# A change to a kernel

A Trainium2 kernel in raw Bass for eight cores. Each change is traced through the code before it is run; then its result is given, and at the end why.

## The inputs

From the reference program:

~~~python
D_MODEL = 1024
BATCH = 2
SEQ = 16384
DEPTH = 4
DEC_BATCH = 8
DEC_SEQ = 32
PAST_LEN = 4096
CHUNK = 64
D_MIX = D_MODEL
D_A = D_MIX // 2
N_A_HEADS = 4
A_HEAD_DIM = D_A // N_A_HEADS
GMLP_CHUNK = 128
D_B = D_MIX // 4
POOL_WINDOWS = (2, 4, 8, 16)
N_POOL_GROUPS = len(POOL_WINDOWS)
POOL_GROUP = D_B // N_POOL_GROUPS
POOL_HIST = max(POOL_WINDOWS) - 1
D_C = D_MIX - D_A - D_B
CONV_W = 3
CONV_HIST = CONV_W - 1
D_IN = 2 * D_A + D_B + 3 * D_C
D_FF = 11 * D_MODEL // 4
EPS = 1e-6
kernel_name = 'hybrid_stream_gmlp_pool_shortconv'
def setup_inputs(seed: int = 0) -> dict:
    key = jax.random.key(seed)
    ks = jax.random.split(key, 24)
    f32 = jnp.float32
    nrm = lambda k, s, sc: jax.random.normal(k, s, f32) * sc
    return {
        'x_prompt': nrm(ks[0], (BATCH, SEQ, D_MODEL), 1.0),
        'x_sample': nrm(ks[1], (DEC_BATCH, DEC_SEQ, D_MODEL), 1.0),
        'state_pool': nrm(ks[2], (DEPTH, DEC_BATCH, POOL_HIST, D_B), 1.0),
        'state_conv': nrm(ks[3], (DEPTH, DEC_BATCH, CONV_HIST, D_C), 1.0),
        'state_ffn_conv': nrm(ks[4], (DEPTH, DEC_BATCH, CONV_HIST, 2 * D_FF), 1.0),
        'norm1_g': 1.0 + nrm(ks[5], (DEPTH, D_MODEL), 0.02),
        'w_in': nrm(ks[6], (DEPTH, D_MODEL, D_IN), D_MODEL ** -0.5),
        'w_s': nrm(ks[7], (DEPTH, N_A_HEADS, GMLP_CHUNK, GMLP_CHUNK), 0.5 * GMLP_CHUNK ** -0.5),
        'b_s': 1.0 + nrm(ks[8], (DEPTH, N_A_HEADS, GMLP_CHUNK), 0.1),
        'w_pool': nrm(ks[9], (DEPTH, N_POOL_GROUPS, POOL_GROUP, POOL_GROUP), POOL_GROUP ** -0.5),
        'pool_scale': 1.0 + nrm(ks[10], (DEPTH, D_B), 0.1),
        'w_conv': nrm(ks[11], (DEPTH, CONV_W, D_C), CONV_W ** -0.5),
        'w_out': nrm(ks[12], (DEPTH, D_MIX, D_MODEL), D_MIX ** -0.5),
        'norm2_g': 1.0 + nrm(ks[13], (DEPTH, D_MODEL), 0.02),
        'w_up': nrm(ks[14], (DEPTH, D_MODEL, 2 * D_FF), D_MODEL ** -0.5),
        'w_fconv': nrm(ks[15], (DEPTH, CONV_W, 2 * D_FF), CONV_W ** -0.5),
        'b_fconv': nrm(ks[16], (DEPTH, 2 * D_FF), 0.02),
        'w_down': nrm(ks[17], (DEPTH, D_FF, D_MODEL), D_FF ** -0.5),
        'final_g': 1.0 + nrm(ks[18], (D_MODEL,), 0.02),
    }
~~~

## The kernel

This version passes the check below. Parts that the changes do not touch are left out, as marked.

~~~python
import numpy as np
import concourse.bass as bass
import concourse.mybir as mybir
from concourse.bass_utils import run_bass_kernel_spmd
F32 = mybir.dt.float32
BF16 = mybir.dt.bfloat16
F16 = mybir.dt.float16
ALU = mybir.AluOpType
AF = mybir.ActivationFunctionType
D = 1024
KC = 8
DEPTH = 4
DFF = 2816
NJ = 22
NCH = 44
EPS = 1e-6
SAMP = 32
MAIN = 4096
SHIFT = 18
HALO = 384
GAP = 2
PX = 14
NTOK = HALO + MAIN + SHIFT
NOUT = MAIN + SHIFT
TAIL0 = HALO + MAIN
NSLOT = 8
SLOT = KC * 256
SQW = 484
YQW = 450
NF = 2
FW = 484
LC = SHIFT + GAP + SAMP
BSW = 128 + LC
O_G1 = 0
O_G2 = O_G1 + DEPTH * KC
O_FG = O_G2 + DEPTH * KC
O_PSC = O_FG + KC
O_WCV = O_PSC + DEPTH * 2
O_WF = O_WCV + DEPTH * 2 * 3
O_BF = O_WF + DEPTH * NCH * 3
O_INVW = O_BF + DEPTH * NCH
O_INVC = O_INVW + 2
O_FLAG = O_INVC + 32
O_EPS = O_FLAG + 1
O_M01 = O_EPS + 1
NCST = O_M01 + 2
class Tile:
    def __init__(self, idx, tok0, T, cut, last, out=None):
        self.idx = idx
# ... lines 50 to 67 left out
    def units(self, start, cut):
        return [(0, start, cut), (1, cut, self.T)]
    def nranges(self, l, ui):
        c0, c1 = (self.V[l], self.cin[l]) if ui == 0 else (self.cin[l], self.T)
        if c1 - c0 <= 512:
            return [(c0, c1)]
        return [(96, c1), (c0, 96)]
def make_tiles():
    ts = [Tile(0, 0, 1024, (576, 640, 704, 704), False, out=(128, 256, 384, 384))]
    for i in range(1, 4):
        ts.append(Tile(i, 1024 + 896 * (i - 1), 896, (448,) * DEPTH, False))
    t0 = 1024 + 896 * 3
    ts.append(Tile(4, t0, NTOK - t0 + GAP + SAMP, (410,) * DEPTH, True))
    return ts
class Count:
    def __init__(self, step=1):
        self.handle, self.step, self.n, self.at, self.was = None, step, 0, {}, {}
    def inc(self, *key):
        self.n += self.step
        self.at[key] = self.n
        return self.handle, self.step
    def also(self, *key):
        self.at[key] = self.n
    def again(self, handle):
        self.handle, self.n, self.was, self.at = handle, 0, self.at, {}
class Queue:
    def __init__(self, e):
        self.e = e
        self.seen = {}
    def wait_ge(self, count, *key):
        if count.handle is None:
            return
        v = count.was[key]
        if self.seen.get(count, 0) < v:
            self.seen[count] = v
            self.e.wait_ge(count.handle, v)
class Rehearsal:
    def __getitem__(self, ix):
        return self
    def matmul(self, *a, **k):
        return self
    def activation(self, *a, **k):
        return self
    def scalar_tensor_tensor(self, *a, **k):
        return self
    def tensor_tensor(self, *a, **k):
        return self
    def tensor_scalar(self, *a, **k):
        return self
    def tensor_copy(self, *a, **k):
        return self
    def memset(self, *a, **k):
        return self
    def dma_start(self, *a, **k):
        return self
    def then_inc(self, *a):
        return self
class Cols:
    def __init__(self, ap, at):
        self.ap = ap
        self.at = at
    def __getitem__(self, ix):
        c, b = ix[-1], self.at[0]
        return self.ap[ix[:-1] + (slice(c.start - b, c.stop - b),)]
TILES = make_tiles()
NFRONT, NBACK = 4, 2
IN_ORDER = [(s, j) for s in range(3) for j in range(2)]
NP = NJ // 2
NG = 3
BLOCKS = 46
B_V, B_U, B_G, B_O, B_UP, B_DN = 3, 5, 7, 8, 12, 34
B_PL = B_DN + 3 * NG
SLOT_PAIRS = [(0, 4), (4, 8), (8, NP)]
DN_DONE = [(1, 0), (0, 0), (0, 1), (3, 0), (1, 1), (2, 0), (2, 1), (3, 1), (6, 0), (4, 0), (7, 0), (5, 0),
           (4, 1), (5, 1), (6, 1), (7, 1)]
T1_AT = {13: (0, 3), 14: (3, 6), 15: (6, 9), 16: (9, NP)}
def build():
    nc = bass.Bass("TRN2", target_bir_lowering=False)
    tiles = TILES
    TMAX = max(t.T for t in tiles)
    TW = max(t.T - t.base for t in tiles)
    T1 = max(t.T for t in tiles if t.idx % 2 == 1)
    NCHK = (TMAX + 127) // 128
    def din(name, shape):
        return nc.dram_tensor(name, list(shape), F32, kind="ExternalInput").ap()
    def dout(name, shape):
        return nc.dram_tensor(name, list(shape), F32, kind="ExternalOutput").ap()
# ... lines 155 to 176 left out
    def sb(name, shape, dt):
        return nc.alloc_sbuf_tensor(name, list(shape), dt)
# ... lines 179 to 198 left out
        def __init__(self):
            self.t = None
            self.off = 0
            self.top = 0
        def skip(self, shape, dt):
            esz = 4 if dt == F32 else 2
            self.off = (self.off + 31) // 32 * 32
            o = self.off
            self.off += int(np.prod(shape[1:])) * esz
            self.top = max(self.top, self.off)
            return (o, shape, dt)
        def view(self, spec):
            o, shape, dt = spec
            n = int(np.prod(shape[1:]))
            if dt == F32:
                ap = self.t[:, o // 4:o // 4 + n]
            else:
                ap = self.t[:].bitcast(BF16)[:, o // 2:o // 2 + n]
            if len(shape) == 3:
                ap = ap.rearrange("p (a b) -> p a b", a=shape[1])
            return ap
    cv = Carver()
    T = TW
# ... lines 222 to 245 left out
    TN = max(t.T - t.cut[l] for t in tiles for l in range(DEPTH))
# ... lines 247 to 254 left out
    def blocks(flat, at_, k, n):
        return flat[:, at_ * TN:(at_ + k) * TN].rearrange("p (a b) -> p a b", a=k)[:, :, 0:n]
    def sums(name, n):
        if name == "T1":
            return [(a, b_ - a, blocks(yflat, a, b_ - a, n)) for a, b_ in T1_AT.values()]
        if name == "T2":
            return [(0, NP, blocks(hflat, 0, NP, n))]
        if name == "T3":
            return [(0, N3, blocks(hflat, NP, N3, n)), (N3, NP - N3, blocks(fflat, 0, NP - N3, n))]
        return [(0, N4, blocks(fflat, NP - N3, N4, n)), (N4, NP - N4, blocks(fflat, NP - N3 + N4, NP - N4, n))]
# ... lines 265 to 268 left out
    def ix(n, dt=F32):
        o = ioff[0]
        ioff[0] += n if dt == F32 else (n + 1) // 2
        assert ioff[0] <= KC * T1
        return xflat[:, o:o + n] if dt == F32 else xflat[:, o:ioff[0]].bitcast(BF16)[:, 0:n]
# ... lines 274 to 285 left out
    ps = nc.alloc_psum_tensor("ps", [128, 8, 512], F32)
    ps_use = {}
    def C(off, n=1):
        return cst[:, off:off + n]
    def xap(t):
        return xbuf[t.idx % 2]
    def block_id(ti, l, i):
        return BLOCKS * (DEPTH * ti + l) + i
# ... lines 294 to 308 left out
    def ring_cols(b):
        if b < B_DN or (b - B_DN) % 3 < 2:
            return SLOT
        return 12 * 128
    def quadrants(ti, l, g, s_):
        pa, pb = SLOT_PAIRS[s_]
        w = ringv(block_id(ti, l, B_DN + 3 * g + s_))
        return [w[:, q * (pb - pa) * 128:(q + 1) * (pb - pa) * 128] for q in range(4)]
    def ringv(i):
        return ring[:, i % NSLOT, 0:ring_cols(i % BLOCKS)]
    def in_range(t, l, gi, s):
        if gi == 0:
            return (t.F[l] if s == 2 else t.Q[l]), t.cin[l]
        return t.cin[l], t.T
    def chunks(t, l):
        return [(a, min(128, t.T - a)) for a in range(t.V[l], t.T, 128)]
    def pieces(q0, q1):
        out = []
        a = q0
        while a < q1:
            cs = a // 128 * 128
            out.append((cs, a, min(cs + 128, q1)))
            a = out[-1][2]
        return out
    def mix_units(t, l):
        return [(t.M[l], t.cut[l]), (t.cut[l], t.T)]
    def ffn_units(t, l):
        return [(t.D[l], t.cut[l]), (t.cut[l], t.T)]
    def halves(t, l):
        m = t.D[l] + (t.T - t.D[l]) // 2
        return [(t.D[l], m), (m, t.T)]
    def ffn_items(t, l):
        out = []
        u = ffn_units(t, l)
        fs = 0
        for j0, j1, us in ((0, NFRONT, (0,)), (0, NFRONT, (1,)), (NFRONT, NJ - NBACK, (2,)),
                           (NJ - NBACK, NJ, (0,)), (NJ - NBACK, NJ, (1,))):
            for j in range(j0, j1):
                w = halves(t, l) if us[0] == 2 else [u[us[0]]]
                out.append((j, us[0], w, fs // 2 % NF, fs % 2))
                fs += len(w)
        return out
    def norm_cols(n):
        ti, l, kind, gi = n
        t = tiles[ti]
        if kind == 2:
            return mix_units(t, l)[gi]
        if l == DEPTH:
            return ffn_units(t, DEPTH - 1)[gi]
        if n[:3] == (0, 0, 1):
            r = t.nranges(0, 0) + t.nranges(0, 1)
            return (r[0], r[2], r[1])[gi]
        (a, e_), = t.nranges(l, gi)
        return a, e_
    def norm_gain(n):
        ti, l, kind, gi = n
        return O_FG if l == DEPTH else (O_G1 if kind == 1 else O_G2) + l * KC
    def order(n):
        if n[2] == 1 and n[1] > 0 and n[3] == 0:
            return [m for m, gi in DN_DONE if gi == 0]
        return list(range(KC))
# ... lines 370 to 377 left out
    def s_by(S, g):
        return g_s if S == "S1" and g < 2 else v_s
    def after(t, l):
        return t.idx, l + 1, 1
    def left_over(t, l):
        if l:
            return [(t.idx, l, 1, 1)]
        return [] if t.first else [(t.idx - 1, DEPTH, 1, 0), (t.idx - 1, DEPTH, 1, 1)]
    s_in, s_mix, s_out, s_sum, s_up, s_dn = [Count() for _ in range(6)]
    a_hist, a_in, a_conv, a_mix, a_sq, a_rs, a_up, a_gate = [Count() for _ in range(8)]
    v_init, v_prep, v_q, v_conv, v_d, v_mix, v_x, v_sq, v_h, v_up, v_t, v_s = [Count() for _ in range(12)]
    g_box, g_sq, g_fix, g_gate, g_s = [Count() for _ in range(5)]
    ring_in = [Count(16) for _ in range(NSLOT)]
# ... lines 391 to 394 left out
    counts = dict(s_in=s_in, s_mix=s_mix, s_out=s_out, s_sum=s_sum, s_up=s_up, s_dn=s_dn, a_hist=a_hist, a_in=a_in,
                  a_conv=a_conv, a_mix=a_mix, a_sq=a_sq, a_rs=a_rs, a_up=a_up, a_gate=a_gate, v_init=v_init,
                  v_prep=v_prep, v_q=v_q, v_conv=v_conv, v_d=v_d, v_mix=v_mix, v_x=v_x, v_sq=v_sq, v_h=v_h, v_up=v_up, v_t=v_t,
                  v_s=v_s, g_s=g_s, g_box=g_box, g_sq=g_sq, g_fix=g_fix, g_gate=g_gate, x_act=x_act, x_low=x_low, cst_in=cst_in,
                  wp_in=wp_in, misc_out=misc_out, v_out=v_out)
# ... lines 400 to 402 left out
    def pe_program(pe):
# ... lines 404 to 406 left out
        def bank(key, freed):
            b = turn[0] % 8
            turn[0] += 1
            if b in holder:
                pe.wait_ge(*holder[b])
            holder[b] = freed
            ps_use[key] = b
            return b
        def weights(i):
            pe.wait_ge(ring_in[i % NSLOT], i)
            return ringv(i)
        def norm_sum(n):
            c0, c1 = norm_cols(n)
            b = bank(("sum",) + n, (a_rs,) + n)
            pe.wait_ge(v_init, "ones")
            if n[:3] == (0, 0, 1):
                src = hid_t if n[3] == 0 else ycat_t
                off = norm_cols((0, 0, 1, 1))[1] - norm_cols((0, 0, 1, 1))[0] if n[3] == 2 else 0
                for k in range(KC):
                    pe.wait_ge(*((v_sq,) if n[3] == 0 and k % 2 else (a_sq,)), *n, k)
                    ins = pe.e.matmul(ps[:, b, 0:c1 - c0], ones_b[:], src[:, k, off:off + c1 - c0], start=k == 0, stop=k == KC - 1)
            else:
                pe.wait_ge(*((g_sq,) if n[1:3] == (0, 1) else (v_sq,)), *n, "sum")
                ins = pe.e.matmul(ps[:, b, 0:c1 - c0], ones_b[:], accb[:, summed[n], 0:c1 - c0], start=True, stop=True)
            ins.then_inc(*s_sum.inc(*n))
        def features(i, j, t, l, c0, c1, key, freed, done, gi, first=False):
            wv = weights(i).rearrange("p (t k m) -> p t k m", t=2, k=KC)
            b = bank(key, freed)
            n = (t.idx, l, 1, gi)
            for k in range(KC):
                pe.wait_ge(v_h, *n, k if first and not (t.last and gi) else "all")
                ins = pe.e.matmul(ps[:, b, 0:c1 - c0], wv[:, j, k, :], h[:, k, 2 + c0:2 + c1], start=k == 0, stop=k == KC - 1)
            ins.then_inc(*done)
        def v_chunk(t, l, c_):
            t0, L = c_
            i = block_id(t.idx, l, B_V)
            w0 = weights(i).rearrange("p (k m) -> p k m", k=4)
            w1 = weights(i + 1).rearrange("p (k m) -> p k m", k=4)
            key = (t.idx, l, "v", t0 // 128)
            b = bank(key, (a_in,) + key)
            if t.idx == 0 and l == 0 and t0 < 96:
                pe.wait_ge(v_h, 0, 0, 1, 2, "all")
            pe.wait_ge(v_h, t.idx, l, 1, 0, "all")
            if t0 + L > t.cin[l]:
                pe.wait_ge(v_h, t.idx, l, 1, 1, "all")
            for k in range(KC):
                ins = pe.e.matmul(ps[0:L, b, :], h[:, k, 2 + t0:2 + t0 + L], (w0, w1)[k // 4][:, k % 4, :], start=k == 0, stop=k == KC - 1)
            ins.then_inc(*s_in.inc(*key))
        def mixer(t, l):
            ti = t.idx
            T = t.T
            for gi in range(2):
                if gi == 1:
                    for c_ in chunks(t, l):
                        if c_[0] + c_[1] <= t.cin[l]:
                            v_chunk(t, l, c_)
                for x_, (s, j) in enumerate(IN_ORDER):
                    if gi == 0 and x_ == 2:
                        for n in left_over(t, l):
                            norm_sum(n)
                    if gi == 0 and x_ == 5 and not left_over(t, l):
                        norm_sum((0, 0, 1, 2))
                        norm_sum((0, 0, 1, 1))
                    c0, c1 = in_range(t, l, gi, s)
                    key = (ti, l, gi, s, j)
                    freed = (v_q, ti, l, gi, j) if s == 1 else (a_in,) + key
                    features(block_id(ti, l, s), j, t, l, c0, c1, key, freed, s_in.inc(*key), gi, x_ == 0)
            for c_ in chunks(t, l):
                if c_[0] + c_[1] > t.cin[l]:
                    v_chunk(t, l, c_)
            units = mix_units(t, l)
            for m in range(4):
                for gi, (c0, c1) in enumerate(units):
                    key = (ti, l, "u", m, gi)
                    features(block_id(ti, l, B_U + m // 2), m % 2, t, l, c0, c1, key, (a_in,) + key, s_in.inc(*key), 1)
            for gi, (q0, q1) in enumerate(units):
                pcs = pieces(q0, q1)
                banks = [bank((ti, l, "mix", gi, hd), (v_mix, ti, l, gi, hd)) for hd in range(4)]
                pe.wait_ge(v_prep, "mix")
                for hd in range(4):
                    r0, o_ = 32 * hd, l * BSW
                    b = banks[hd]
                    first_m = True
                    i = 0
# ... lines 491 to 534 left out
                if gi == 1:
                    norm_sum((ti, l, 2, 0))
                for m in range(KC):
                    wv = weights(block_id(ti, l, B_O + m // 2)).rearrange("p (t k m) -> p t k m", t=2, k=KC)
                    b = bank((ti, l, "o", m, gi), (v_x, ti, l, 2, m, gi))
                    for x_, k in enumerate((0, 1, 2, 3, 6, 7, 4, 5)):
                        if 4 <= k < 6:
                            pe.wait_ge(a_mix, ti, l, gi, k - 4)
                        else:
                            pe.wait_ge(v_mix, ti, l, gi, k)
                        ins = pe.e.matmul(ps[:, b, 0:q1 - q0], wv[:, m % 2, k, :], ycat[:, k, q0:q1], start=x_ == 0, stop=x_ == KC - 1)
                    ins.then_inc(*s_out.inc(ti, l, m, gi))
        def ffn(t, l):
            ti = t.idx
            for x_, (j, u, us, fi, fh) in enumerate(ffn_items(t, l)):
                wv = weights(block_id(ti, l, B_UP + j)).rearrange("p (k t m) -> p k t m", k=KC, t=2)
                n = us[0][1] - us[0][0]
                if u == 2 and turn[0] % 2:
                    turn[0] += 1
                for t_ in range(2):
                    for hf, (a, e_) in enumerate(us):
# ... lines 556 to 558 left out
                        for k in range(KC):
                            pe.wait_ge(v_h, ti, l, 2, min(u, 1), k if x_ == 0 and t_ == 0 else "all")
                            ins = pe.e.matmul(ps[:, b, 0:n + 2], wv[:, k, t_, :], h[:, k, a:e_ + 2], start=k == 0, stop=k == KC - 1)
                    ins.then_inc(*s_up.inc(ti, l, j, u, t_))
                if x_ == 0:
                    norm_sum((ti, l, 2, 1))
            units = ffn_units(t, l)
            nu = t.T - t.cut[l]
            ahead = l == DEPTH - 1 and not t.last
            def gate_of(k, gi):
                pe.wait_ge(g_gate, ti, l, k, 2 if NFRONT <= k < NJ - NBACK else gi)
            def product(name, g, pa=0, pb=NP):
                n = nu
                A, S, T_ = {"P1": (0, None, None), "P2": (1, None, None), "P3": (1, "S4", None), "P4": (3, None, "T4"),
                            "P5": (2, "S1", "T1"), "P6": (0, "S2", "T2"), "P7": (2, "S3", "T3")}[name]
                if name == "P3" and g == NG - 1:
                    A = 2
# ... lines 576 to 608 left out
            def plain(m, gi):
                b = bank((ti, l, "d", m, gi), (v_x, ti, l, 1, m, gi))
                c0, c1 = units[gi]
                for k in range(NJ):
                    c = NJ * (m - 2 * NG) + k
                    w = weights(block_id(ti, l, B_PL + c // 16))
                    gate_of(k, gi)
                    ins = pe.e.matmul(ps[:, b, 0:c1 - c0], w[:, (c % 16) * 128:(c % 16 + 1) * 128], hid[:, k, c0:c1],
                                      start=k == 0, stop=k == NJ - 1)
                ins.then_inc(*s_dn.inc(ti, l, m, gi))
# ... lines 619 to 625 left out
            if ahead:
                norm_sum((ti + 1, 0, 1, 0))
            product("P5", 0)
            product("P5", 1)
            if ahead:
                norm_sum((ti + 1, 0, 1, 1))
            product("P6", 0)
            product("P6", 1)
# ... lines 634 to 650 left out
            if not ahead:
                norm_sum(after(t, l) + (0,))
            plain(6, 1)
            plain(7, 1)
        norm_sum((0, 0, 1, 0))
        for t in tiles:
            at[0] = t.base
            for l in range(DEPTH):
                mixer(t, l)
                ffn(t, l)
        norm_sum((tiles[-1].idx, DEPTH, 1, 1))
    def act_program(act):
        turn = [0]
        holder = {}
        def copy(out, in_, done, func=AF.Copy, **kw):
            return act.e.activation(out=out, in_=in_, func=func, **kw).then_inc(*done)
        def rs(n):
            c0, c1 = norm_cols(n)
            r = rstd[:, c0:c1]
            act.wait_ge(s_sum, *n)
            act.wait_ge(cst_in, "cst")
            copy(r, ps[:, ps_use.get(("sum",) + n, 0), 0:c1 - c0], a_rs.inc(*n, "ln"), AF.Ln, bias=C(O_EPS), scale=1.0 / D)
            act.wait_ge(a_rs, *n, "ln")
            copy(r, r, a_rs.inc(*n), AF.Exp, scale=-0.5)
        def square(n, p, src):
            c0, c1 = norm_cols(n)
            t = tiles[n[0]]
            by = g_sq if n[1:3] == (0, 1) else v_sq
            bufs = nq if n[2] == 2 else yq
            k = order(n)[p]
# ... lines 681 to 686 left out
            if own in holder:
                act.wait_ge(*holder[own])
            holder[own] = ((g_sq,) + n + (p,)) if 0 < p < KC - 2 else (by,) + n + ("sum",)
            ps_use[("sq",) + n + (p,)] = slot
            act.wait_ge(*src)
            copy(bufs[slot][:, 0:c1 - c0], xap(t)[:, k, c0:c1], a_sq.inc(*n, p), AF.Square)
        def direct(n, buf, off, ks, src):
            c0, c1 = norm_cols(n)
            for k in ks:
                act.wait_ge(*src(k))
                copy(buf[:, k, off:off + c1 - c0], xap(tiles[0])[:, k, c0:c1], a_sq.inc(*n, k), AF.Square)
        def v_chunk(t, l, c_):
            t0, L = c_
            ci = t0 // 128
            key = (t.idx, l, "v", ci)
            b = ps_use.get(key, 0)
            act.wait_ge(s_in, *key)
            if t.last and L < 128:
                copy(vt[0:L, ci, :], ps[0:L, b, :], a_in.inc(*key, "vt"))
                if l:
                    act.wait_ge(v_out, l - 1)
                copy(vf[0:L, :], ps[0:L, b, :], a_in.inc(*key))
            else:
                copy(vt[0:L, ci, :], ps[0:L, b, :], a_in.inc(*key))
        def mixer(t, l):
            ti, T = t.idx, t.T
            F, Q0, M = t.F[l], t.Q[l], t.M[l]
            s0 = T - SAMP
            if l or ti:
                p = (ti, l - 1) if l else (ti - 1, DEPTH - 1)
                act.wait_ge(s_dn, *p, KC - 1, 1)
            else:
                act.wait_ge(v_init, "hist")
                act.wait_ge(s_sum, 0, 0, 1, 0)
            if ti:
                act.wait_ge(a_hist, ti - 1, l, "p")
            copy(P[:, :, F:F + 16], phist[:, l, :, :], a_hist.inc(ti, l, "P"))
            if not t.first:
                copy(h[:, :, 0:2], hhist[:, l, :, :], a_hist.inc(ti, l, "h"))
            for gi in range(2):
                if gi == 1:
                    for c_ in chunks(t, l):
                        if c_[0] + c_[1] <= t.cin[l]:
                            v_chunk(t, l, c_)
                for x_, (s, j) in enumerate(IN_ORDER):
                    if gi == 0 and x_ == 2:
                        for n in left_over(t, l):
                            rs(n)
                        copy(Q[:, :, Q0:Q0 + 2], qhist[:, l, :, :], a_hist.inc(ti, l, "Q"))
                    if gi == 0 and x_ == 3 and not left_over(t, l):
                        direct((0, 0, 1, 2), ycat_t, norm_cols((0, 0, 1, 1))[1] - norm_cols((0, 0, 1, 1))[0], range(KC),
                               lambda k: (x_low, "x"))
                        direct((0, 0, 1, 1), ycat_t, 0, range(KC), lambda k: (x_in[1], 0, 1))
                    if gi == 0 and x_ == 5 and not left_over(t, l):
                        rs((0, 0, 1, 2))
                        rs((0, 0, 1, 1))
                    c0, c1 = in_range(t, l, gi, s)
                    key = (ti, l, gi, s, j)
                    b = ps_use.get(key, 0)
                    if s == 0:
                        act.wait_ge(s_in, *key)
                        copy(acc[:, j, c0:c1], ps[:, b, 0:c1 - c0], a_in.inc(*key))
                    elif s == 2:
                        act.wait_ge(s_in, *key)
                        if t.last and gi == 1:
                            copy(P[:, j, 16 + c0:16 + s0], ps[:, b, 0:s0 - c0], a_in.inc(*key, "p"))
                            copy(P[:, j, 16 + PX + s0:16 + PX + c1], ps[:, b, s0 - c0:c1 - c0], a_in.inc(*key))
                        else:
                            copy(P[:, j, 16 + c0:16 + c1], ps[:, b, 0:c1 - c0], a_in.inc(*key))
            if t.last:
                act.wait_ge(ini[6], "i")
                act.wait_ge(ini[7], "i")
# ... lines 759 to 764 left out
            for j in range(2):
                act.wait_ge(v_q, ti, l, 1, j)
                copy(acc[:, j, M:T], Q[:, j, 2 + M:2 + T], a_conv.inc(ti, l, j), AF.Identity, scale=C(O_WCV + (l * 2 + j) * 3 + 2))
            if not t.last:
                copy(qhist[:, l, :, :], Q[:, :, T:T + 2], a_hist.inc(ti, l, "q"))
# ... lines 770 to 789 left out
            for gi, (q0, q1) in enumerate(units):
                for j in range(2):
                    act.wait_ge(s_mix, ti, l, gi, 4 + j)
                    copy(ycat[:, 4 + j, q0:q1], ps[:, ps_use.get((ti, l, "p", gi, j), 0), 0:q1 - q0], a_mix.inc(ti, l, gi, j),
                         AF.Identity, scale=C(O_PSC + l * 2 + j))
                if gi == 1:
                    rs((ti, l, 2, 0))
                for m in range(KC):
                    square((ti, l, 2, gi), m, (v_x, ti, l, 2, m, gi))
        def ffn(t, l):
# ... lines 800 to 802 left out
            held = {}
            def silu(x_):
                j, u, us, fi, fh = items[x_]
                n = us[0][1] - us[0][0]
                buf = fscr[0][fi][:, fh:fh + len(us), 0:n]
                act.wait_ge(v_up, ti, l, j, u, 0)
                if t.last and u:
                    act.wait_ge(g_fix, l, j, u, 0)
                copy(buf, buf, a_gate.inc(ti, l, j, u), AF.Silu)
            for x_, (j, u, us, fi, fh) in enumerate(items):
                np_ = len(us)
                n = us[0][1] - us[0][0]
# ... lines 815 to 821 left out
                for t_ in range(2):
# ... lines 823 to 830 left out
                    copy(fscr[t_][fi][:, fh:fh + np_, 0:n], ps[:, b:b + np_, 2:n + 2], a_up.inc(ti, l, j, u, t_), AF.Identity,
                         bias=C(O_BF + l * NCH + c), scale=C(O_WF + (l * NCH + c) * 3 + 2))
                if x_ == 0:
                    rs((ti, l, 2, 1))
                else:
                    silu(x_ - 1)
                if u == 2 and ahead:
                    n_, k = ahead.pop(0)
# ... lines 839 to 863 left out
    def dve_program(dve):
        def stt(out, in0, scalar, in1, op0, op1, done):
            dve.e.scalar_tensor_tensor(out=out, in0=in0, scalar=scalar, in1=in1, op0=op0, op1=op1).then_inc(*done)
        def tt(out, in0, in1, op, done):
            dve.e.tensor_tensor(out=out, in0=in0, in1=in1, op=op).then_inc(*done)
        def scale(n, ka, kb):
            c0, c1 = norm_cols(n)
            t = tiles[n[0]]
            x = xap(t)
            dve.wait_ge(a_rs, *n)
            for k in range(ka, kb):
                if n[1] == DEPTH:
                    stt(x[:, k, c0:c1], x[:, k, c0:c1], C(norm_gain(n) + k), rstd[:, c0:c1], ALU.mult, ALU.mult, v_h.inc(*n, k))
                else:
                    stt(h[:, k, 2 + c0:2 + c1], x[:, k, c0:c1], C(norm_gain(n) + k), rstd[:, c0:c1], ALU.mult, ALU.mult,
                        v_h.inc(*n, k))
            if kb == KC and n[1] < DEPTH:
                if t.last and c1 == t.T:
                    s0 = t.T - SAMP
                    dve.wait_ge(v_h, *n, KC - 1)
                    dve.e.memset(h[:, :, s0:s0 + 2], 0.0).then_inc(*v_h.inc(*n, "all"))
                else:
                    v_h.also(*n, "all")
        def tail(n):
            c0, c1 = norm_cols(n)
            bufs = nq if n[2] == 2 else yq
            p6, p7, p0 = [bufs[ps_use.get(("sq",) + n + (k,), 0)][:, 0:c1 - c0] for k in (6, 7, 0)]
            dve.wait_ge(a_sq, *n, 7)
            tt(p6, p6, p7, ALU.add, v_sq.inc(*n, "pair"))
            dve.wait_ge(v_sq, *n, "pair")
            dve.wait_ge(g_sq, *n, KC - 3)
            tt(accb[:, summed[n], 0:c1 - c0], p0, p6, ALU.add, v_sq.inc(*n, "sum"))
        def prep():
            nm = DEPTH * 4
# ... lines 898 to 901 left out
               v_prep.inc("wc"))
            dve.e.tensor_copy(out=bsh, in_=bsf).then_inc(*v_prep.inc("bh"))
            dve.wait_ge(v_prep, "bh")
            tt(bsr, bsf, bsh, ALU.subtract, v_prep.inc("br"))
            dve.wait_ge(v_prep, "br")
            dve.e.tensor_scalar(out=bsf, in0=bsh, scalar1=C(O_M01), scalar2=None, op0=ALU.mult).then_inc(*v_prep.inc("bm"))
            dve.wait_ge(v_prep, "bm")
            stt(bs2[:], bsr, C(O_M01 + 1), bsf, ALU.mult, ALU.add, v_prep.inc("mix"))
        def prep2():
            wf = cst[:, O_WF:O_WF + DEPTH * NCH * 3].rearrange("p (c t) -> p c t", t=3)
            nn = DEPTH * NCH
            dve.wait_ge(ini[5], "i")
            tt(fix[:], sffn, wf[:, :, 0:1].broadcast_to([128, nn, 2]), ALU.mult, v_prep.inc("f0"))
            tt(ftmp, sffn[:, :, 1:2], wf[:, :, 1:2], ALU.mult, v_prep.inc("f1"))
            dve.wait_ge(v_prep, "f1")
            tt(fix[:, :, 0:1], fix[:, :, 0:1], ftmp, ALU.add, v_prep.inc("fix"))
        def add(t, l, kind, m, gi, c0, c1, src):
            x = xap(t)
            dve.wait_ge(s_out if kind == 2 else s_dn, t.idx, l, m, gi)
            b = ps_use.get((t.idx, l, src, m, gi), 0)
            tt(x[:, m, c0:c1], ps[:, b, 0:c1 - c0], x[:, m, c0:c1], ALU.add, v_x.inc(t.idx, l, kind, m, gi))
        def mixer(t, l):
            ti, T = t.idx, t.T
            F, Q0, M = t.F[l], t.Q[l], t.M[l]
            s0 = T - SAMP
            units = mix_units(t, l)
            for gi in range(2):
                if gi == (0 if l else 1):
                    for n in left_over(t, l):
                        scale(n, 0, KC)
                if gi == 1 and not left_over(t, l):
                    scale((0, 0, 1, 2), 0, KC)
                    scale((0, 0, 1, 1), 0, KC)
                if gi == 1 and t.first and l < 2:
                    (prep, prep2)[l]()
                c0, c1 = in_range(t, l, gi, 1)
                for j in range(2):
                    dve.wait_ge(s_in, ti, l, gi, 1, j)
                    dve.wait_ge(a_in, ti, l, gi, 0, j)
                    tt(Q[:, j, 2 + c0:2 + c1], ps[:, ps_use.get((ti, l, gi, 1, j), 0), 0:c1 - c0], acc[:, j, c0:c1], ALU.mult,
                       v_q.inc(ti, l, gi, j))
            for j in range(2):
                wc = O_WCV + (l * 2 + j) * 3
                dve.wait_ge(v_q, ti, l, 1, j)
                dve.wait_ge(a_conv, ti, l, j)
                stt(acc[:, j, M:T], Q[:, j, 1 + M:1 + T], C(wc + 1), acc[:, j, M:T], ALU.mult, ALU.add, v_conv.inc(ti, l, j, 1))
                dve.wait_ge(v_conv, ti, l, j, 1)
                stt(acc[:, j, M:T], Q[:, j, M:T], C(wc), acc[:, j, M:T], ALU.mult, ALU.add, v_conv.inc(ti, l, j))
            dve.wait_ge(g_box, ti, l, 3)
            dve.wait_ge(a_hist, ti, l, "q")
            for j in range(2):
                for half in range(2):
                    src = A1 if half == 0 else A2
                    p0, p1 = half * 64, half * 64 + 64
                    for x_, (a, e_, o) in enumerate([(M, s0, 0), (s0, T, PX)] if t.last else [(M, T, 0)]):
                        stt(d_b[p0:p1, j, a:e_], src[p0:p1, j, 16 + o + a:16 + o + e_], cst[p0:p1, O_INVW + j:O_INVW + j + 1],
                            P[p0:p1, j, 16 + o + a:16 + o + e_], ALU.mult, ALU.subtract, v_d.inc(ti, l, j, half, x_))
                    if t.first:
                        a0 = 16 + HALO
                        dve.wait_ge(v_d, ti, l, j, half, 0)
                        tt(src[p0:p1, j, a0:a0 + 16], src[p0:p1, j, a0:a0 + 16],
                           cst[p0:p1, O_INVC + 16 * j:O_INVC + 16 * j + 16], ALU.mult, v_d.inc(ti, l, j, half, "cnt"))
                        dve.wait_ge(v_d, ti, l, j, half, "cnt")
                        tt(d_b[p0:p1, j, HALO:HALO + 16], src[p0:p1, j, a0:a0 + 16], P[p0:p1, j, a0:a0 + 16], ALU.subtract,
                           v_d.inc(ti, l, j, half, "own"))
                v_d.also(ti, l, j)
            for gi, (q0, q1) in enumerate(units):
                n = q1 - q0
                for hd in range(4):
                    dve.wait_ge(s_mix, ti, l, gi, hd)
                    dve.wait_ge(a_in, ti, l, "u", hd, gi)
                    tt(ycat[:, hd, q0:q1], ps[:, ps_use.get((ti, l, "mix", gi, hd), 0), 0:n], u_b[:, hd, q0:q1], ALU.mult,
                       v_mix.inc(ti, l, gi, hd))
                if t.last:
                    dve.wait_ge(v_out, l)
                for j in range(2):
                    dve.wait_ge(s_mix, ti, l, gi, 6 + j)
                    dve.wait_ge(v_conv, ti, l, j)
                    tt(ycat[:, 6 + j, q0:q1], ps[:, ps_use.get((ti, l, "g", gi, j), 0), 0:n], acc[:, j, q0:q1], ALU.mult,
                       v_mix.inc(ti, l, gi, 6 + j))
                if gi == 1:
                    scale((ti, l, 2, 0), 0, 2)
                for m in range(KC):
                    add(t, l, 2, m, gi, q0, q1, "o")
                    if gi == 1 and 1 <= m < 4:
                        scale((ti, l, 2, 0), 2 * m, 2 * m + 2)
                tail((ti, l, 2, gi))
        def ffn(t, l):
            ti, T = t.idx, t.T
            units = ffn_units(t, l)
            nu = T - t.cut[l]
            B12, B11 = [hid_t[:, 0:NP, c0 - t.base:c1 - t.base] for c0, c1 in units]
            B22, B21 = [hid_t[:, NP:NJ, c0 - t.base:c1 - t.base] for c0, c1 in units]
            def gates_of(k, gi):
                dve.wait_ge(g_gate, ti, l, k, 2 if NFRONT <= k < NJ - NBACK else gi)
            for x_, (j, u, us, fi, fh) in enumerate(ffn_items(t, l)):
                np_ = len(us)
                n = us[0][1] - us[0][0]
                for t_ in range(2):
                    c = t_ * NJ + j
                    wo = O_WF + (l * NCH + c) * 3
                    b = ps_use.get((ti, l, "up", j, u, t_, 0), 0)
                    buf = fscr[t_][fi][:, fh:fh + np_, 0:n]
                    dve.wait_ge(a_up, ti, l, j, u, t_)
                    stt(buf, ps[:, b:b + np_, 1:n + 1], C(wo + 1), buf, ALU.mult, ALU.add, v_up.inc(ti, l, j, u, t_, 1))
                    dve.wait_ge(v_up, ti, l, j, u, t_, 1)
                    stt(buf, ps[:, b:b + np_, 0:n], C(wo), buf, ALU.mult, ALU.add, v_up.inc(ti, l, j, u, t_))
                if x_ == 0:
                    scale((ti, l, 2, 1), 0, KC)
                if u == 2 and j in T1_AT:
                    i_ = list(T1_AT).index(j)
# ... lines 1013 to 1039 left out
            def part(name, g, m, gi, bank_of, before=None):
                dve.wait_ge(s_dn, ti, l, name, g)
                if before:
                    dve.wait_ge(v_x, *before)
                c0, c1 = units[gi]
                b = ps_use.get((ti, l, bank_of, g), 0)
                done = v_x.inc(ti, l, "d", name, g)
                if (name, g) in last_part:
                    v_x.also(ti, l, 1, m, gi)
                tt(x[:, m, c0:c1], ps[:, b, 0:c1 - c0], x[:, m, c0:c1], ALU.add, done)
            last_part = [(nm, g) for nm in ("P2", "P3", "P7", "P4") for g in range(NG)]
            def p1(g):
                part("P1", g, 2 * g, 1, "dA")
            def p2(g):
                part("P2", g, 2 * g, 1, "dC", (ti, l, "d", "P1", g))
            def p5(g):
                part("P5", g, 2 * g + 1, 0, "dB")
            def p6(g):
                part("P6", g, 2 * g, 0, "dA")
            def p3(g):
                part("P3", g, 2 * g, 0, "dB", (ti, l, "d", "P6", g))
            def p7(g):
                part("P7", g, 2 * g + 1, 0, "dA", (ti, l, "d", "P5", g))
            def p4(g):
                part("P4", g, 2 * g + 1, 1, "dA")
# ... lines 1065 to 1113 left out
            if ahead:
                scale((ti + 1, 0, 1, 0), 0, KC)
            else:
                tail(after(t, l) + (0,))
# ... lines 1118 to 1126 left out
            if ahead:
                scale((ti + 1, 0, 1, 1), 0, KC)
                add(t, l, 1, 6, 1, units[1][0], units[1][1], "d")
                add(t, l, 1, 7, 1, units[1][0], units[1][1], "d")
                tail(after(t, l) + (0,))
            else:
                scale(after(t, l) + (0,), 0, 4)
                add(t, l, 1, 6, 1, units[1][0], units[1][1], "d")
                scale(after(t, l) + (0,), 4, KC)
                add(t, l, 1, 7, 1, units[1][0], units[1][1], "d")
            tail(after(t, l) + (1,))
# ... lines 1138 to 1144 left out
        for k in range(1, KC, 2):
            dve.wait_ge(*((x_in[0], 0, 0) if k < 4 else (x_act, "x")))
            tt(hid_t[:, k, 0:c1 - c0], x[:, k, c0:c1], x[:, k, c0:c1], ALU.mult, v_sq.inc(*n, k))
        scale(n, 0, KC)
        for t in tiles:
            at[0] = t.base
            for l in range(DEPTH):
                mixer(t, l)
                ffn(t, l)
        scale((tiles[-1].idx, DEPTH, 1, 1), 0, KC)
    def pool_program(pool):
        def load(i):
            if i < BLOCKS * DEPTH * len(tiles):
                pool.e.dma_start(out=ringv(i), in_=block_src(i)).then_inc(*ring_in[i % NSLOT].inc(i))
        def refill(i, done):
            pool.wait_ge(*done)
            load(i + NSLOT)
        def tt(out, in0, in1, op, done):
            pool.e.tensor_tensor(out=out, in0=in0, in1=in1, op=op).then_inc(*done)
        def sum_square(n, k):
            if 0 < k < KC - 2:
                c0, c1 = norm_cols(n)
                bufs = nq if n[2] == 2 else yq
                s_, p = [bufs[ps_use.get(("sq",) + n + (i,), 0)][:, 0:c1 - c0] for i in (k, 0)]
                pool.wait_ge(a_sq, *n, k)
                if k > 1:
                    pool.wait_ge(g_sq, *n, k - 1)
                tt(p, p, s_, ALU.add, g_sq.inc(*n, k))
        def tail(n):
            c0, c1 = norm_cols(n)
            p6, p7, p0 = [yq[ps_use.get(("sq",) + n + (k,), 0)][:, 0:c1 - c0] for k in (6, 7, 0)]
            pool.wait_ge(a_sq, *n, 7)
            tt(p6, p6, p7, ALU.add, g_sq.inc(*n, "pair"))
            pool.wait_ge(g_sq, *n, "pair")
            tt(accb[:, summed[n], 0:c1 - c0], p0, p6, ALU.add, g_sq.inc(*n, "sum"))
        def mixer(t, l):
            ti, T, F = t.idx, t.T, t.F[l]
            for s in range(3):
                refill(block_id(ti, l, s), (s_in, ti, l, 1, s, 1))
            W = 16 + T + t.px
# ... lines 1185 to 1206 left out
        def ffn(t, l):
            ti, T = t.idx, t.T
            items = ffn_items(t, l)
            ahead = [((ti + 1, 0, 1, i), k) for i in range(2) for k in range(KC)] if l == DEPTH - 1 and not t.last else []
            def gate(x_):
                j, u, us, fi, fh = items[x_]
                np_, n = len(us), us[0][1] - us[0][0]
                c0, c1 = us[0][0], us[-1][1]
                pool.wait_ge(a_gate, ti, l, j, u)
                pool.wait_ge(v_up, ti, l, j, u, 1)
                if t.last and u:
                    pool.wait_ge(g_fix, l, j, u, 1)
                tt(hid[:, j, c0:c1].rearrange("p (a b) -> p a b", a=np_), fscr[0][fi][:, fh:fh + np_, 0:n],
                   fscr[1][fi][:, fh:fh + np_, 0:n], ALU.mult, g_gate.inc(ti, l, j, u))
            def weight_sum(g, s_):
                i = block_id(ti, l, B_DN + 3 * g + s_)
                A11, A12, A21, A22 = quadrants(ti, l, g, s_)
                pool.wait_ge(ring_in[i % NSLOT], i)
                tt(A21, A21, A22, ALU.add, g_s.inc(ti, l, "S1", g, s_))
            first_sums = {17: (0, 0), 18: (0, 1), 19: (0, 2), 20: (1, 0), 21: (1, 1)}
            for x_, (j, u, us, fi, fh) in enumerate(items):
                if x_:
                    gate(x_ - 1)
                if u == 2 and ahead:
                    n_, k = ahead.pop(0)
# ... lines 1232 to 1248 left out
            def given_back(g):
                for s_ in range(3):
                    refill(block_id(ti, l, B_DN + 3 * g + s_), (s_dn, ti, l, "P4", g, s_))
            def squares(a, b_):
                for m, gi in DN_DONE[a:b_]:
                    n_ = after(t, l) + (gi,)
                    sum_square(n_, order(n_).index(m))
# ... lines 1256 to 1275 left out
    def sp_program(sp):
        stored = [0]
        def store(dst, src):
            i = stored[0]
            stored[0] += 1
            sp.e.dma_start(out=dst, in_=src).then_inc(*y_out[i % 4].inc(i // 4))
        def stores(n):
            t = tiles[n[0]]
            c0, c1 = norm_cols(n)
            x = xap(t)
            a, e_ = max(c0, HALO if t.first else 0), min(c1, t.nreal)
            o0 = t.tok0 + a - HALO
            step = 2 if t.last and n[3] == 1 else KC
            for k in range(0, KC, step):
                sp.wait_ge(v_h, *n, k + step - 1)
                store(yT_d[:, k:k + step, o0:o0 + e_ - a], x[:, k:k + step, a:e_])
                if step < KC:
                    store(ysT_d[:, k:k + step, :], x[:, k:k + step, t.T - SAMP:t.T])
        def stored_all():
            for i in range(4):
                if stored[0] > i:
                    sp.wait_ge(y_out[i], (stored[0] - 1 - i) // 4)
        def load_x(t):
            stored_all()
            if t.idx == 1:
                sp.wait_ge(v_prep, "fix")
            for i, (c0, c1) in enumerate([(0, t.cin[0]), (t.cin[0], t.T)]):
                sp.e.dma_start(out=xap(t)[:, :, c0:c1], in_=xT[:, :, t.tok0 + c0:t.tok0 + c1]).then_inc(*x_in[t.idx % 2 * 2 + i].inc(t.idx, i))
        t0 = tiles[0]
        ca = t0.cin[0]
        x0 = xap(t0)
        sp.e.dma_start(out=x0[:, 0:4, 96:ca], in_=xT[:, 0:4, 96:ca]).then_inc(*x_in[0].inc(0, 0))
        sp.e.dma_start(out=cst[:], in_=cst_d).then_inc(*cst_in.inc("cst"))
        sp.e.dma_start(out=x0[:, :, 0:96], in_=xT[:, :, 0:96]).then_inc(*x_low.inc("x"))
        sp.wait_ge(x_in[0], 0, 0)
        sp.e.dma_start(out=x0[:, :, ca:t0.T], in_=xT[:, :, ca:t0.T]).then_inc(*x_in[1].inc(0, 1))
        sp.wait_ge(ring_in[3], 3)
        sp.wait_ge(ring_in[4], 4)
        for i, (dst, src) in enumerate([
                (wsTf, wsT_d), (maskt, mask_d), (wsCf[0:LC], wsC_d), (maskC[0:LC], maskC_d), (bsf, bs2_d), (sffn, sffn_d),
                (pso[:, :, 1, :, :], spool_d), (qso[:, :, 1, :, :], sconv_d)]):
            sp.e.dma_start(out=dst, in_=src).then_inc(*ini[i].inc("i"))
        for t in tiles:
            at[0] = t.base
            for l in range(DEPTH):
                if l == 0 and t.idx:
                    stores((t.idx - 1, DEPTH, 1, 1))
                if l == 2 and not t.last:
                    load_x(tiles[t.idx + 1])
                if t.last:
                    L = t.T % 128
                    sp.wait_ge(a_in, t.idx, l, "v", t.T // 128)
                    sp.e.dma_start(out=o_v[:, l, :], in_=vf[L - SAMP:L, :]).then_inc(*v_out.inc(l))
            stores((t.idx, DEPTH, 1, 0))
        tl = tiles[-1].idx
        stores((tl, DEPTH, 1, 1))
        sp.wait_ge(a_hist, tl, DEPTH - 1, "p")
        sp.wait_ge(a_up, tl, DEPTH - 1, NJ - 1, 1, 1)
        sp.e.dma_start(out=o_pool, in_=pso[:]).then_inc(*misc_out.inc(0))
        sp.e.dma_start(out=o_conv, in_=qso[:]).then_inc(*misc_out.inc(1))
        sp.e.dma_start(out=o_ffn, in_=upst[:]).then_inc(*misc_out.inc(2))
        stored_all()
        sp.wait_ge(misc_out, 2)
        sp.wait_ge(v_out, DEPTH - 1)
    for program in (pe_program, act_program, dve_program, pool_program, sp_program):
        program(Queue(Rehearsal()))
    from contextlib import ExitStack
    with ExitStack() as es:
        for nm, c_ in counts.items():
            c_.again(es.enter_context(nc.semaphore(nm)))
        block = es.enter_context(nc.Block())
        @block.sync
        def _(e):
            sp_program(Queue(e))
        @block.gpsimd
        def _(e):
            pool_program(Queue(e))
        @block.tensor
        def _(e):
            pe_program(Queue(e))
        @block.scalar
        def _(e):
            act_program(Queue(e))
        @block.vector
        def _(e):
            dve_program(Queue(e))
    return nc
def _fm(a):
    a = np.asarray(a, np.float32)
    n = a.shape[-1] // 128
    a = a.reshape(a.shape[:-1] + (n, 128))
    return np.ascontiguousarray(np.moveaxis(a, -1, 0))
# ... lines 1368 to 1445 left out
_CACHE = {}
def run(inp):
# ... lines 1448 to 1477 left out
    R = res.results
# ... lines 1479 to 1487 left out
    def pool_out(a):
        return a[:, :, :, 1:].transpose(1, 3, 2, 0).reshape(DEPTH, 15, 256)
    def conv_out(a):
        return a.transpose(1, 3, 2, 0).reshape(DEPTH, 2, 256)
    def ffn_out(a):
        return a.transpose(1, 3, 2, 0).reshape(DEPTH, 2, 2 * DFF)
# ... lines 1494 to 1503 left out
def kernel(**inputs):
    return run(inputs)
~~~

## The check

Each version is built for the chip and then run in the instruction-level simulator with its race detector on. The run must end, and the outputs must be finite and agree with the reference within bounds. A version can fail by a data race, a semaphore race, a deadlock, NaN or inf, wrong values, a read of memory that it has not written, or a refusal by the build. The simulator fills memory that was never written with NaN and refuses most reads of bytes that still belong to an earlier tile. The race detector takes semaphore waits and drains, with what follows from them, as order. Queue order serves between TensorE's matmuls and transposes, except in the row-tile case below; on another engine it does not order a compute instruction's write after an earlier compute instruction's read, whatever the distance. It also counts as data races, when nothing orders them, two engines on one PSUM bank and 32-partition quadrant, reads included; two matmuls from different row tiles of one tiling mode into one bank and quadrant; and two Pool instructions in which different Q7 cores both read or both write the same 16 partitions, the cores being counted from each operand's start partition. A wait on an engine's compute instruction covers its earlier compute instructions. Most reads of SBUF or PSUM bytes last written under another tensor's name are refused, padding included.

## Change 1, to the kernel above

~~~diff
--- before.py
+++ after.py
@@ -460,8 +460,11 @@
                     for c_ in chunks(t, l):
                         if c_[0] + c_[1] <= t.cin[l]:
                             v_chunk(t, l, c_)
+                    if l == 0:
+                        for n in left_over(t, l):
+                            norm_sum(n)
                 for x_, (s, j) in enumerate(IN_ORDER):
-                    if gi == 0 and x_ == 2:
+                    if gi == 0 and x_ == 2 and l:
                         for n in left_over(t, l):
                             norm_sum(n)
                     if gi == 0 and x_ == 5 and not left_over(t, l):
@@ -728,8 +731,12 @@
                     for c_ in chunks(t, l):
                         if c_[0] + c_[1] <= t.cin[l]:
                             v_chunk(t, l, c_)
+                if gi == (0 if l else 1):
+                    late = [2] if l else [0]
+                else:
+                    late = []
                 for x_, (s, j) in enumerate(IN_ORDER):
-                    if gi == 0 and x_ == 2:
+                    if x_ in late:
                         for n in left_over(t, l):
                             rs(n)
                         copy(Q[:, :, Q0:Q0 + 2], qhist[:, l, :, :], a_hist.inc(ti, l, "Q"))
@@ -925,8 +932,11 @@
             F, Q0, M = t.F[l], t.Q[l], t.M[l]
             s0 = T - SAMP
             units = mix_units(t, l)
+            finals = left_over(t, l) if l == 0 else []
+            for n in finals:
+                dve.wait_ge(v_sq, *n, "sum")
             for gi in range(2):
-                if gi == (0 if l else 1):
+                if gi == 0 and l:
                     for n in left_over(t, l):
                         scale(n, 0, KC)
                 if gi == 1 and not left_over(t, l):
@@ -940,6 +950,8 @@
                     dve.wait_ge(a_in, ti, l, gi, 0, j)
                     tt(Q[:, j, 2 + c0:2 + c1], ps[:, ps_use.get((ti, l, gi, 1, j), 0), 0:c1 - c0], acc[:, j, c0:c1], ALU.mult,
                        v_q.inc(ti, l, gi, j))
+            if finals:
+                scale(finals[0], 0, KC)
             for j in range(2):
                 wc = O_WCV + (l * 2 + j) * 3
                 dve.wait_ge(v_q, ti, l, 1, j)
@@ -983,6 +995,8 @@
                     scale((ti, l, 2, 0), 0, 2)
                 for m in range(KC):
                     add(t, l, 2, m, gi, q0, q1, "o")
+                    if gi == 0 and finals:
+                        scale(finals[1], m, m + 1)
                     if gi == 1 and 1 <= m < 4:
                         scale((ti, l, 2, 0), 2 * m, 2 * m + 2)
                 tail((ti, l, 2, gi))
~~~

### Trace

**1. The diff, hunk by hunk.**
- PE mixer: for `l == 0` the two `norm_sum(n)` of `left_over` move from gi 0, `x_ == 2`, to gi 1, after the first v chunks. Touches two PSUM banks, `accb`, `s_sum`.
- ACT mixer: `late` moves `rs(n)` and the `Q[:, :, Q0:Q0 + 2]` history copy for `l == 0` to gi 1, `x_ == 0`. Touches `rstd`, `Q`, `qhist`, `a_rs`, `a_hist`.
- DVE mixer top: `finals` and a wait on `v_sq` "sum" for both. The `scale` at gi 1 for `l == 0` goes.
- DVE after the Q products: `scale(finals[0], 0, KC)`. Touches the previous tile's `x`, `rstd`, `v_h`.
- DVE out-projection, gi 0: `scale(finals[1], m, m + 1)` for m 0 to 7.

**2. Do the engines agree on when the moved work runs?** For tile 1, `left_over` gives n = (0, 4, 1, 0) and (0, 4, 1, 1). PE: six gi 0 features, v chunks, two sums, six gi 1 features. ACT: four gi 0 copies (s 0 and s 2), v chunks, two `rs`, `Q` copy, gi 1 copies. Same order on both. For `l` of 1 to 3, `late = [2]` at gi 0 and `[]` at gi 1, and PE uses `x_ == 2 and l`: unchanged. For tile 0, layer 0, the list is empty and only the `Q` copy moves.

**3. Do the counters still have valid targets?** Each program is rehearsed and values are keyed, so `v_h`, `a_rs` and `a_hist` are renumbered together, and each is incremented by one engine. `scale(finals[1], m, m + 1)` makes key (…, m) once per m. SP's `stores` of this norm waits `v_h, *n, 7`, made at m 7. `n[1] < DEPTH` is false, so no "all" key is due. Its repeated `a_rs` wait is dropped by `seen`, which is sound because the first trip waited.

**4. Can PE stall on a bank?** With turns counted from the mixer's start on tile 1: features 0 to 5, v chunks from 6 (about three), then the sums at about 9 and 10, then gi 1. Each use waits the holder eight turns back. Turns 2 and 3 are held by `v_q` of gi 0. The DVE reaches those after `dve.wait_ge(v_sq, *n, "sum")`, which is on its own earlier `tail`, already in program order before the mixer. That tail needs `a_sq` and `g_sq` from the previous ffn. No cycle there. The sum banks are held by `(a_rs,) + n`, and ACT's `rs` needs only `s_sum` and `cst_in`. The number of turns in the mixer is unchanged, so later parity and bank pairing are also unchanged.

**5. Can the DVE wait close a cycle?** `scale(finals[0])` waits `a_rs`. ACT reaches that `rs` after gi 0 copies and v-chunk copies, all fed by PE without needing gi 1 products from the DVE. `scale(finals[1], m)` needs nothing newer. PE's out-projection banks wait `v_x`, which follows each add; the scales in between cannot block. SP's `load_x` at `l == 2` waits its stores, whose `v_h` keys now come in layer 0's mixer, still before layer 2. That order closes it.

**6. Is `rstd` overwritten before the later reads?** The next ACT writer is `rs((ti, 0, 2, 0))`, whose columns overlap the previous tile's. It waits `s_sum`, from `norm_sum((ti, l, 2, 0))` at gi 1, which waits `v_sq, *n, "sum"`. The DVE issues that in `tail((ti, l, 2, 0))`, after the gi 0 loop with m 7's scale. A wait on an engine's compute instruction covers its earlier compute instructions, so all eight reads precede the write. In the other direction, `rs(finals)` must follow `scale((ti, 0, 1, 1))`. That scale precedes `tail(after(t, l) + (0,))` and `tail(after(t, l) + (1,))` on the DVE, which feed the two sums and then `s_sum`. The read for gain 0 and the `Ln` output are likewise ordered.

**7. Is `accb` kept until PE reads it later?** Which slot `summed[n]` names is in a left-out line. The next printed DVE writer is `tail((ti, 0, 2, 0))`, after `scale(finals[1])`, which waited `a_rs` for both sums; so PE's reads are done. No printed Pool tail call lies in the mixer, whose Pool body is partly left out.

**8. Does the moved `Q` history copy race?** It writes Q0 and Q0+1. DVE's gi 0 products start at `2 + c0` with c0 = Q0, so they are disjoint. Readers: DVE conv reads `Q[:, j, M:T]` after `a_conv, ti, l, j`; ACT issues that after the copy, so the wait covers it. For `qhist`, ACT reads it at the copy and later writes it with key "q". On ACT, queue order does not order a write after a read. The chain is: copy, then `a_in` of (gi 1, 0, j), then DVE `dve.wait_ge(a_in, ti, l, gi, 0, j)`, `v_q` of gi 1, then `act.wait_ge(v_q, ti, l, 1, j)` before the write. Since the copy stands before the `x_ == 0` activation, the chain holds. Tile 0 follows the same chain.

**9. What did the removed early waits order?** Formerly DVE waited `a_rs` of both finals before gi 1, so its later writes followed its own `tail` reads of `yq`. Now `a_rs` of finals[1] comes only after the `ycat` products. Should `yq` lie in the free end of `ycat`, the DVE writes of `ycat` would have to follow those reads. The new `dve.wait_ge(v_sq, *n, "sum")` for both norms, at the mixer's top, supplies it: DVE's tails are complete. ACT's own `ycat[:, 4 + j]` write waits `s_mix`, a matmul after `d_b`, written by the DVE after that wait.
ACT also loses its early `s_sum` wait before writing `P` at `x_` 4 and 5 and before `vt`. Only buffers that the DVE tail still reads or writes would matter: `yq` and `accb`. Their placement is left out; the width `YQW = 450` beside T1's 11 × 448 columns fits the tail of `yflat`, not shown. The mixer top's `s_dn, *p, KC - 1, 1` still orders ACT after the down-projection matmuls, which covers their reads of `hid` and the sums. No printed line puts `yq` on `P` or `vt`.

**10. Same-engine and cross-engine order on `x`.** `scale(finals[…])` reads the previous tile's `x`, written by DVE `part` and `add` calls before the tails; the `a_rs` wait covers them through `v_sq`. ACT's squares of those columns finished before `tail`'s `a_sq, *n, 7`. The neighbouring `add` writes the other `xbuf` half, so in-place scaling does not touch it. The scale is legal as before: fp32 SBUF operands and a `[P, 1]` scalar.

**11. Values.** Columns, gain (`O_FG`) and `rstd` are the same, and each k is scaled exactly once: finals[0] by one call, finals[1] by eight. Stores wait key 7 of each norm.

**12. Weighing.** The riskiest access is the read of `rstd` by `scale(finals[1], m, m + 1)`, closed by `tail((ti, l, 2, gi))` standing after the loop and PE's wait on its "sum". The loss of the old early wait is made good on the DVE by the new `v_sq` waits. What remains is left-out buffer placement against ACT's earlier `P` and `vt` writes, a possible race that no printed line supports. The forecast is a pass.

Verdict before the run: it passes the check (chance of passing: 80 in 100).

### Result

The version deadlocked.

~~~text
DeadlockException: Deadlock detected!
simulate(): machine quiescent with 5 timeline(s) still parked — deadlock:
  Core 0: DVE waits for SP, SP waits for DVE.
  Core 0: DVE is stuck at I-56434 (EventSemaphore, just before kernel.py:875): v_out (Sem136) is 0 and must be >= 16. SP I-93 (DMACopy, kernel.py:1342) would add 16, but comes 3 instructions after I-90, where SP is stuck; 3 more instructions would add to it.
  Core 0: SP is stuck at I-90 (EventSemaphore, just before kernel.py:1295): v_h (Sem122) is 593 and must be >= 601. DVE I-56443 (TensorScalarPtr, kernel.py:873) would add 1, but comes 9 instructions after I-56434, where DVE is stuck; 142 more instructions would add to it.
  Core 0: ACT is stuck at I-46373 (EventSemaphore, just before kernel.py:669): v_x (Sem120) is 658 and must be >= 659. DVE I-56441 (TensorTensor, kernel.py:875) would add 1, but comes 7 instructions after I-56434, where DVE is stuck; 163 more instructions would add to it.
  Core 0: PE is stuck at I-33732 (EventSemaphore, just before kernel.py:548): v_mix (Sem119) is 196 and must be >= 197. DVE I-56436 (TensorTensor, kernel.py:875) would add 1, but comes 2 instructions after I-56434, where DVE is stuck; 43 more instructions would add to it.
  Core 0: PL is stuck at I-4288 (EventSemaphore, just before kernel.py:1177): a_sq (Sem110) is 596 and must be >= 598. ACT I-46374 (Activation, kernel.py:669) would add 1, but comes 1 instruction after I-46373, where ACT is stuck; 127 more instructions would add to it.
~~~

## Trying a fix

DVE is stuck because v_out is 0, not 16; SP I-93 adds it. SP is stuck at I-90 because v_h is 593, not 601: exactly eight scales are missing. On tile 4, layer 0, `stores((t.idx - 1, DEPTH, 1, 1))` waits for key 7 of tile 3's second final norm and stands before the `vf` copy that raises v_out. The change put those eight scales, `scale(finals[1], m, m + 1)`, after `dve.wait_ge(v_out, l)`. ACT (v_x), PE (v_mix) and PL (a_sq) only follow. A repair must issue the `vf` copy before waiting for that norm. Moving the SP stores keeps the late scales and leaves the DVE's v_out guard in place. Layers 1 to 3 have no such stores, and tile 3's first final norm is scaled before the guard.

~~~diff
--- before.py
+++ after.py
@@ -1333,6 +1333,4 @@
             at[0] = t.base
             for l in range(DEPTH):
-                if l == 0 and t.idx:
-                    stores((t.idx - 1, DEPTH, 1, 1))
                 if l == 2 and not t.last:
                     load_x(tiles[t.idx + 1])
@@ -1341,4 +1339,6 @@
                     sp.wait_ge(a_in, t.idx, l, "v", t.T // 128)
                     sp.e.dma_start(out=o_v[:, l, :], in_=vf[L - SAMP:L, :]).then_inc(*v_out.inc(l))
+                if l == 0 and t.idx:
+                    stores((t.idx - 1, DEPTH, 1, 1))
             stores((t.idx, DEPTH, 1, 0))
         tl = tiles[-1].idx
~~~

SP now needs only ACT's last v chunk before it raises v_out, and that chunk needs neither the scales of finals[1] nor the v_out wait. The DVE then passes its guard and makes the eight scales that the stores await. On tiles 1 to 3 the SP order is unchanged, since `load_x` comes at layer 2. The remaining risk is a race over left-out buffer placement that the deadlock hid. A pass is more likely. Chance of passing: 84 in 100.

The patched version passed the check.

The run confirms that the reordered SP stream ends with correct outputs; the patched version was not run on a chip. It cures the cycle and adds no wait, but tile 3's second final stores now stand behind layer 0's `vf` copy. "A repair must issue the `vf` copy before" is too strong: scaling before the DVE's guard would also break the cycle. "SP now needs only ACT's last v chunk" omits the first final norm's stores, which SP also passes first.

## Why change 1 failed

What follows a parked wait in an engine's stream does not run: this is the rule that the message shows. Formerly the scales of both final norms ran at gi 1 of the DVE's Q product loop, before its `v_out` wait, so the stores could complete. Tiles 1 to 3 escape because both the wait and the `o_v` store are under `t.last`. A chip would hang on these semaphores too (not run); the Trainium skill's page "Debugging Trainium Hangs" lists an unsatisfiable set of semaphore waits as a cause.

The trace in hindsight. Step 5 went wrong. It declared that "`scale(finals[1], m)` needs nothing newer" and closed SP with "still before layer 2". It checked only `load_x`, and not SP's instructions between the delayed stores and layer 2, nor the waits that the DVE passes before the new scales. Walking tile 4, layer 0 on both engines would have given the cycle.

Step 3 met the delayed `v_h` key 7 and stopped at its target value. Step 4's "Turns 2 and 3 are held by `v_q`" is right by `IN_ORDER`, and its no-cycle finding covers only those banks. Step 12 ranked `rstd` as the riskiest access; the moved increment of `v_h` was the riskier one. The patched version leaves the new scales where the change put them and moves the SP stores.

To carry over. When a change moves an increment later on one engine, list what the waiting engine issues after that wait, and check that the first engine waits for none of it, directly or through another engine, before the moved increment, including trips guarded by `t.last`.
